# A change to a kernel

A Trainium2 kernel in raw Bass. Each change is traced through the code before it is run; then its result is given, and at the end why.

## The inputs

From the reference program:

~~~python
D_MODEL = 1024
BATCH = 1
SEQ = 1024
DEPTH = 2
CTX_LEN = 256
GRID_W = 64
HEAD_DIM = 64
A_Q_HEADS = 8
A_KV_HEADS = 2
A_GROUP = A_Q_HEADS // A_KV_HEADS
WINDOW = 128
ATTN_BLOCK = 128
ROPE_BASE = 10000.0
GLA_HEADS = 4
GLA_DK = 64
GLA_DV = 128
GLA_RANK = 16
GLA_TAU = 16.0
GLA_CHUNK = 64
A_Q_W = A_Q_HEADS * HEAD_DIM
A_KV_W = A_KV_HEADS * HEAD_DIM
GLA_K_W = GLA_HEADS * GLA_DK
GLA_V_W = GLA_HEADS * GLA_DV
EVEN_SPLITS = (A_Q_W, A_KV_W, A_KV_W, GLA_K_W, GLA_K_W, GLA_V_W, GLA_V_W, 2 * GLA_RANK)
EVEN_IN = sum(EVEN_SPLITS)
MIX_W = A_Q_W + GLA_V_W
CONV_W = 3
N_GROUPS = 4
EXPERTS_PER_GROUP = 8
N_EXPERTS = N_GROUPS * EXPERTS_PER_GROUP
TOP_K = 2
D_EXPERT = 512
MOE_BLOCK = 128
N_EVEN = (DEPTH + 1) // 2
N_ODD = DEPTH // 2
DEEPNORM_ALPHA = (2.0 * DEPTH) ** 0.25
DEEPNORM_BETA = (8.0 * DEPTH) ** -0.25
LN_EPS = 1e-5
RMS_EPS = 1e-6
kernel_name = 'hybrid_dit_swa_gla_shortconv_hmoe'
_drawn_inputs = setup_inputs
def setup_inputs(seed: int = 0) -> dict:
    key = jax.random.key(seed)
    ks = jax.random.split(key, 25)
    D = D_MODEL
    def nrm(k, shape, s):
        return jax.random.normal(k, shape, jnp.float32) * s
    return {
        'x': nrm(ks[0], (BATCH, SEQ, D), 1.0),
        'c': nrm(ks[1], (BATCH, D), 1.0),
        'ctx': nrm(ks[2], (BATCH, CTX_LEN, D), 1.0),
        'c_ctx': nrm(ks[3], (D,), 1.0),
        'w_in_even': nrm(ks[4], (N_EVEN, D, EVEN_IN), D ** -0.5),
        'w_out_even': nrm(ks[5], (N_EVEN, MIX_W, D), MIX_W ** -0.5 * DEEPNORM_BETA),
        'attn_sink': nrm(ks[6], (N_EVEN, A_Q_HEADS), 1.0),
        'gla_wa2': nrm(ks[7], (N_EVEN, 2, GLA_RANK, GLA_K_W), GLA_RANK ** -0.5),
        'gla_ba': nrm(ks[8], (N_EVEN, 2, GLA_K_W), 0.1),
        'gla_norm_w': 1.0 + nrm(ks[9], (N_EVEN, GLA_V_W), 0.02),
        'w_in_odd': nrm(ks[10], (N_ODD, D, 3 * D), D ** -0.5),
        'conv_w': nrm(ks[11], (N_ODD, CONV_W, D), CONV_W ** -0.5),
        'conv_b': nrm(ks[12], (N_ODD, D), 0.02),
        'w_out_odd': nrm(ks[13], (N_ODD, D, D), D ** -0.5 * DEEPNORM_BETA),
        'ada_w': nrm(ks[14], (DEPTH, D, 6 * D), 0.5 * D ** -0.5),
        'ada_b': nrm(ks[15], (DEPTH, 6 * D), 0.02),
        'ln_w': 1.0 + nrm(ks[16], (DEPTH, 2, D), 0.02),
        'ln_b': nrm(ks[17], (DEPTH, 2, D), 0.02),
        'router_wg': nrm(ks[18], (DEPTH, D, N_GROUPS), D ** -0.5),
        'router_bg': nrm(ks[19], (DEPTH, N_GROUPS), 0.01),
        'router_we': nrm(ks[20], (DEPTH, D, N_EXPERTS), D ** -0.5),
        'router_be': nrm(ks[21], (DEPTH, N_EXPERTS), 0.01),
        'moe_w1': nrm(ks[22], (DEPTH, N_EXPERTS, D, D_EXPERT), D ** -0.5),
        'moe_w3': nrm(ks[23], (DEPTH, N_EXPERTS, D, D_EXPERT), D ** -0.5),
        'moe_w2': nrm(ks[24], (DEPTH, N_EXPERTS, D_EXPERT, D), D_EXPERT ** -0.5 * DEEPNORM_BETA),
    }
def setup_inputs(seed=0):
    import zlib
    import numpy as np
    out = dict(_drawn_inputs(seed))
    spreads = {}
    factors = {'ctx': 7.578,
     'c_ctx': 4.34,
     'attn_sink': 64.0,
     'gla_wa2': 6.463,
     'gla_ba': 8.0,
     'gla_norm_w': 64.0,
     'conv_b': 21.867,
     'ada_b': 3.816,
     'router_bg': 58.212,
     'router_be': 56.04}
    for name, (base, spread) in spreads.items():
        noise = np.random.default_rng([zlib.crc32(name.encode()), seed]).standard_normal(out[name].shape)
        drawn = base * np.exp(spread * noise) if base else spread * noise
        out[name] = __import__('jax').numpy.asarray(drawn.astype(out[name].dtype))
    for name, factor in factors.items():
        out[name] = (out[name] * factor).astype(out[name].dtype)
    return out
~~~

## The kernel

This version passes the check below. Parts that the changes do not touch are left out, as marked.

~~~python
from contextlib import ExitStack
import numpy as np
import concourse.bass as bass
from concourse import mybir
D, SEQ, CTX, DEPTH = 1024, 1024, 256, 2
P = 128
NT, NTC = SEQ // P, (SEQ + CTX) // P
KC = D // P
EVEN_IN = 2336
Q0, K0, V0, GQ0, GK0, GV0, R0, G0 = 0, 512, 640, 768, 1024, 1280, 1792, 2304
HEADS, HD = 8, 64
GH, DV = 4, 128
NE, NG, DE = 32, 4, 512
# ... lines 14 to 32 left out
for _b in range(NB + 1):
    _new = [q for q in STEPS[_b] if FIRST[q] == _b] if _b < NB else []
    PIECES += [(m, h, q) for m in (0, 1) for h in range(2) for q in _new]
# ... lines 36 to 42 stand in the diff
SLOT_OF, BEFORE, LAST_IN, FILLS, _held = {}, {}, {}, [0] * SLOTS, []
for _n, _piece in enumerate(PIECES):
# ... lines 45 to 49 left out
    FILLS[_slot] += 1
    LAST_IN[_slot] = _piece
    _held = sorted(_held + [(freed(_piece), _n, _slot, _piece)])
# ... lines 53 to 59 stand in the diff
ROWS = 2 * SEQ
ALPHA = (2.0 * DEPTH) ** 0.25
# ... lines 62 to 71 left out
C_W = _n
C_FIRST = C_AT["pick"][1]
def constants():
    c = np.zeros((P, C_W), np.float32)
    def put(name, a):
        lo, hi = C_AT[name]
        c[:, lo:hi] = a
# ... lines 79 to 86 stand in the diff
    put("rest1", (same & (i[:, None] < i[None, :])) / 16.0)
    put("causal0", same & (i[:, None] <= i[None, :]))
    put("causal1", same & (i[:, None] >= i[None, :]))
# ... lines 90 to 118 left out
def program(nc, T, out):
    f32, i32, b16 = mybir.dt.float32, mybir.dt.int32, mybir.dt.bfloat16
    ALU, ACT, AX = mybir.AluOpType, mybir.ActivationFunctionType, mybir.AxisListType
    MUL, ADD, SUB, MAX, MIN = ALU.mult, ALU.add, ALU.subtract, ALU.max, ALU.min
    ctx = ExitStack()
    with ctx:
        sems = {}
        def S(name):
            if name not in sems:
                sems[name] = ctx.enter_context(nc.semaphore(name))
            return sems[name]
# ... lines 130 to 139 left out
            def wait(self):
                self.eng.wait_ge(self.sem, self.n)
        bigA = sb("bigA", [P, 24576])
        bigB = sb("bigB", [P, 10240])
        bigC = sb("bigC", [P, 8192])
        misc = sb("misc", [P, C_W + 512 + 512 + NTC * P])
        cst = misc[:, 0:C_W]
        gate = sb("gate", [P, 2, D])
        lnwb = sb("lnwb", [P, 2 * D])
        lnw, lnb = lnwb[:, 0:D], lnwb[:, D:]
# ... lines 150 to 158 left out
        def bank(b, n=1):
            return banks[b // 2][:, (b % 2) * 512:(b % 2 + n) * 512]
        def cc(name):
            lo, hi = C_AT[name]
            return cst[:, lo:hi]
        ident = cc("ident")
        def at(big, off, *shape):
            n = int(np.prod(shape))
            v = big[:, off:off + n]
            if len(shape) == 1:
                return v
            names = "abcd"[:len(shape)]
            return v.rearrange(f"p ({' '.join(names)}) -> p {' '.join(names)}", **dict(zip(names[1:], shape[1:])))
        def wide(ap, shape):
            return ap.to_broadcast(shape)
# ... lines 174 to 180 left out
        modc = col(32).rearrange("p (m k s) -> p m k s", m=2, k=KC)
        modx = col(80).rearrange("p (r k) -> p r k", k=KC)
        biasc = col(96).rearrange("p (l m k) -> p l m k", l=2, k=KC)
# ... lines 184 to 190 left out
        mv = col(4).rearrange("p (j s) -> p j s", j=2)
        sd, nm = (col(2) for _ in range(2))
        rs = col(NT)
# ... lines 194 to 206 left out
        y_dram = [nc.dram_tensor(f"y_rows{l}", [ROWS, D], f32, kind="Internal").ap() for l in range(DEPTH)]
        proj = at(bigA, 0, NTC, EVEN_IN)
# ... lines 209 to 217 stand in the diff
        gates_log = [at(bigC, 4096 + 512 * t, 512) for t in range(NT)] + [at(bigA, 23360 + 512 * t, 512) for t in range(2)]
        mixG = [lnwb[:, 1280:1792], at(bigC, 3584, 512), proj[:, 8, 0:512], at(bigA, 23360, 512), at(bigA, 23872, 512),
# ... lines 220 to 222 left out
        hh = at(bigC, 0, NT, D)
# ... lines 224 to 236 left out
        zt0, xin = [bigA[:, 14528:14528 + D], bigB[:, 3072:4096]], at(bigB, 0, 2, D)
# ... lines 238 to 243 left out
        def slot_space(n):
            if n == 18:
                return lnwb[:, :]
            if n >= 16:
# ... lines 248 to 253 stand in the diff
        def w2_at(n, k):
            return slot_at(n, k)
        w13_over = [at(bigA, 4096 * n, KC, 512) for n in range(2)]
# ... lines 257 to 270 left out
        zt1 = [bigA[:, 12288 + D * j:12288 + D * (j + 1)] for j in range(2)]
# ... lines 272 to 278 left out
        pick = route[:, 544:1056].rearrange("p (k t e) -> p k t e", k=2, t=NT)
# ... lines 280 to 324 left out
        def over_count(eng, l):
            eng.wait_ge(S("routed"), 8 * l + 8)
# ... lines 327 to 334 left out
                            block_(i, j)
        groups = [(0, 512), (512, 512), (2048, 288), (1536, 512), (1024, 512)]
# ... lines 337 to 344 stand in the diff
        lots_d = {41: (0, 5), 45: (5, NTC)}
        gate_order = [8, 9, 0, 7, 1, 6, 2, 5, 3, 4]
        def unit_cols(g, t):
            return groups[g] if t < NT else ctx_cols[g]
# ... lines 349 to 357 left out
        def mod_of(l, sub, s=0):
            if l == 0 and sub == 0:
                return modc[:, 0, :, s], modc[:, 1, :, s]
            r = 6 * l + 3 * sub - 2
            return modx[:, r], modx[:, r + 1]
# ... lines 363 to 370 left out
        def parts(ap):
            return [ap[:, k, :] for k in range(KC)]
# ... lines 373 to 394 left out
        def cols(ap, n=KC):
            return ap.rearrange("p (q k) -> p k q", k=n)
        @block.sync
        def _(sp):
            def load(dst, src, name, **how):
# ... lines 400 to 406 stand in the diff
            load(craw[:, 1, :], T["c_ctx"].rearrange("(p k) -> p k", k=KC), "cond_in")
# ... lines 408 to 443 stand in the diff
            for t in range(3, NTC):
                x_tile(t)
                for n in range(2 * t - 2, 2 * t):
                    ada_part(n)
            for n in range(2 * NTC - 2, 30):
                ada_part(n)
# ... lines 450 to 457 stand in the diff
            load(wa2x[0:16, 0:256], T["gla_wa2"][0, 0], "wa2_in")
            load(wa2x[16:32, 256:512], T["gla_wa2"][0, 1], "wa2_in")
            load(wa2x[32:33, :], T["gla_ba"][0].rearrange("(o d) n -> o (d n)", o=1), "wa2_in")
# ... lines 461 to 489 left out
            def piece(l, n):
                m, h, q = PIECES[n]
                if n >= SLOTS:
                    m_was, h_was, q_was = BEFORE[n]
                    if m_was < 2:
                        sp.wait_ge(S(f"h_mm{l}"), 4 * LAST[q_was] + 2 * m_was + h_was + 1)
                    else:
                        sp.wait_ge(S(f"y_mm{l}"), LAST[q_was] + 1)
                if n == SLOTS:
                    sp.wait_ge(S("routed"), 8 * l + 6)
                src = T[("moe_w1", "moe_w3", "moe_w2")[m]][l].rearrange("e (p h k) n -> p e h (k n)", p=P, h=2)[:, :, h]
                if q < FIXED:
                    src = src[:, q, :]
                else:
# ... lines 504 to 509 stand in the diff
                    b0, b1 = SLOT_BLOCKS[slot]
                    dst = bigA[:, D * b0:D * (b0 + 2)]
                    if b1 != b0 + 1:
                        dst, src = blocks[:, b0:b1 + 1:b1 - b0, :], src.rearrange("p (b n) -> p b n", b=2)
                load(dst, src, f"w_in_{slot}")
            def store(l, t):
                sp.wait_ge(S("ln"), 2 * l * NT + t + 1)
                sp.dma_start(h_dram[l][t * P:(t + 1) * P, :], hh[:, t]).then_inc(S("rows_out"), 16)
# ... lines 518 to 548 left out
            for l in range(DEPTH):
                if l:
                    for t in range(NT - 1):
                        store(1, t)
                        if t % 2:
# ... lines 554 to 573 stand in the diff
                        sp.wait_ge(S("routed"), 8 * l + 7)
# ... lines 575 to 588 left out
                for n, slot in enumerate(ROW_SLOTS):
                    last_use(slot)
                    dst = blocks[:, 12 + 2 * n:14 + 2 * n, :] if n < 2 else hh[:, 2 * n:2 * n + 2]
# ... lines 592 to 650 left out
        def _(pe):
            mm, tp = nc.tensor.matmul, nc.tensor.transpose
            def transposes(src, b, n=KC):
                for k in range(n):
                    last = tp(bank(b + k // 4)[:, (k % 4) * P:(k % 4 + 1) * P], cols(src, n)[:, k, :], ident)
                return last
            def fill(b, n):
# ... lines 658 to 717 stand in the diff
                at_ = lo - groups[g][0]
                if n == 0 or units[n - 1][0] != g:
                    pe.wait_ge(S(f"w_in{g % 2}"), 16 * (g // 2 + 1))
                if n < NT or t >= NT and g == 1:
                    u_ready(t)
                if n >= 3:
                    pe.wait_ge(S(evicted(n - 3)[0]), evicted(n - 3)[1])
                for k in range(KC):
                    if k == KC // 2 and 2 * n in sums_after:
                        partial_T(sums_after[2 * n])
                    last = mm(bank(n % 3)[:, 0:w], uT[:, k, t * P:(t + 1) * P], wring[:, g % 2, k, at_:at_ + w],
                              start=(k == 0), stop=(k == KC - 1))
                last.then_inc(S("proj_mm"), 1)
                if 2 * n + 1 in sums_after:
                    partial_T(sums_after[2 * n + 1])
# ... lines 733 to 744 left out
            def side(t):
# ... lines 746 to 753 left out
                if t < NT:
                    pe.wait_ge(S("rope"), t + 1)
                    for r in range(4):
                        for g in range(2):
                            mm(bank(b)[HD * g:HD * g + HD, r * P:(r + 1) * P],
                               proj[:, t, (4 * g + r) * HD:(4 * g + r + 1) * HD], ident, start=True, stop=True,
                               skip_group_check=True)
# ... lines 761 to 763 left out
                tp(bank(b + 1)[0:32, P:2 * P], proj[:, t, G0:G0 + 32], ident).then_inc(S("side_T"), 1)
            def decay_gates(lo, hi):
# ... lines 766 to 769 left out
                pe.wait_ge(S("k_ev"), NTC)
                if lo:
                    pe.wait_ge(S("gate_d"), lo)
# ... lines 773 to 799 stand in the diff
                    gate_rows(0, diag0[:, 0], 4)
                    gate_rows(1, diag0[:, 1], 6)
                if 0 <= n - side_from < NTC:
# ... lines 803 to 807 left out
            pe.wait_ge(S("gate_d"), NTC)
            def scores(p):
                n, r, keys, lo, hi = pair_at(p)
                parts = [(max(lo, 0), 256, keys[0][1]), (256, 512, NT)] + ([(512, 640, n + 1)] if hi == 640 else [])
                if p:
                    pe.wait_ge(S("s_ev"), 2 * p)
                for c0, c1, t in parts:
# ... lines 815 to 817 left out
                    for g in range(2):
                        last = mm(banks[g][:, c0:c1], proj[HD * g:HD * g + HD, n, r * P:(r + 1) * P],
                                  kT[HD * g:HD * g + HD, t:t + (c1 - c0) // P, :], start=True, stop=True,
                                  skip_group_check=True)
# ... lines 822 to 971 left out
                transposes((zt0, zt1)[l][t % 2], 6).then_inc(S("tile_T"), 1)
# ... lines 973 to 1232 left out
                transposes(hh[:, t], (2, 6)[t % 2]).then_inc(S("tile_T"), 1)
# ... lines 1234 to 1262 left out
        def _(act):
            A = Steps(act, "act_step")
            go = nc.scalar.activation
            def modulated(dst, b, mod, done, k0=0, k1=4):
                shift, scale = mod
                for k in range(k0, k1):
                    last = go(dst[k], bank(b + k // 4)[:, (k % 4) * P:(k % 4 + 1) * P], ACT.Identity,
                              bias=shift[:, k:k + 1], scale=scale[:, k:k + 1])
                last.then_inc(S(done), 1)
            def gate_row(n, j, b):
                act.wait_ge(S("gate_rows"), n + 1)
                dst = gate[:, j, :].rearrange("p (q k) -> p k q", k=KC)
# ... lines 1275 to 1303 stand in the diff
                    gate_row(1, 1, 6)
                if 0 <= n - side_from < NT:
                    t = n - side_from
                    act.wait_ge(S("side_T"), t + 1)
                    go(proj[:, t, 0:512], bank(4 + 2 * (t % 2)), ACT.Copy).then_inc(S("q_ev"), 1)
                if n == last_unit[3]:
                    for t in range(NT):
# ... lines 1311 to 1313 left out
                        go(r_gate, r_gate, ACT.Silu).then_inc(S("r_silu"), 1)
# ... lines 1315 to 1354 left out
            for slot in range(SLOTS_ALL):
# ... lines 1356 to 1374 left out
                if slot >= 6 and slot % 4 == 2:
# ... lines 1376 to 1379 left out
                    go(per_sum_rows, bank(7), ACT.Copy).then_inc(S("r_sb"), 1)
            act.wait_ge(S("ms_ok"), NT // 2)
            go(rms, ms, ACT.Sqrt, bias=epsc[:, 1:2], scale=1.0 / DV).then_inc(S("root"), 1)
            def ln(norm, t, src):
# ... lines 1384 to 1389 stand in the diff
                act.wait_ge(S("routed"), 8 * l + 1)
                go(g_exp, g_dif, ACT.Exp)
                go(ex, dlt, ACT.Exp).then_inc(S("route_a"), 1)
                def rows_T(b, j, at_=2, done=f"xT_ev{l}"):
                    act.wait_ge(S(f"x_T{l}"), b + 1)
                    modulated(parts(xT[:, j]), at_, mod_of(l, 1), done)
                def silu(b):
                    act.wait_ge(S(f"h_mm{l}"), 4 * b + 2)
                    go(sg, bank(0), ACT.Silu).then_inc(S(f"silu_a{l}"), 1)
                def gated(b):
                    act.wait_ge(S(f"g_T{l}"), b + 1)
                    go(gT[:, 0:2, :].rearrange("p k i -> p (k i)"), bank(4)[:, 0:256], ACT.Copy).then_inc(S(f"gT_ev{l}"), 1)
# ... lines 1402 to 1421 left out
            def router_rows(l, t):
                act.wait_ge(S("tile_T"), 2 * NT * l + t + 1)
                go(hT_run(l, t % 2, 0), bank(6), ACT.Copy).then_inc(S("tile_a"), 1)
            def mixed_T(t):
                act.wait_ge(S("mix_T"), t + 1)
                if t >= 2:
                    act.wait_ge(S("out_mm"), 2 * t - 2)
                go(mixT[:, t % 2].rearrange("p k i -> p (k i)"), bank(4), ACT.Copy).then_inc(S("mix_a"), 1)
            mixed_T(0)
            for t in range(NT):
                if t + 1 < NT:
# ... lines 1433 to 1441 stand in the diff
            def stream_T(t):
                act.wait_ge(S("tile_T"), NT + t + 1)
                modulated(parts(u1T[:, :, t * P:(t + 1) * P]), (2, 6)[t % 2], normed_mod(1), "tile_a")
# ... lines 1445 to 1452 left out
            def conv_copies(s):
# ... lines 1454 to 1461 left out
                go(part2[s % 2], bank(SUM_BANK[s % 2]), ACT.Copy).then_inc(S("conv_a"), 1)
# ... lines 1463 to 1465 left out
                go(part5, bank(CROSS_BANK[s % 2]), ACT.Copy).then_inc(S("conv_a"), 1)
                if m != 2:
# ... lines 1468 to 1470 left out
                    go(conv_dst(s, 1, 0), by_tile(bank(SUM_BANK[s % 2])), ACT.Copy).then_inc(S("conv_a"), 1)
            for s in range(len(SETS)):
                conv_copies(s)
# ... lines 1474 to 1482 stand in the diff
        @block.vector
        def _(dve):
# ... lines 1485 to 1490 left out
            def modulated(dst, b, mod, done):
                shift, scale = mod
                for k in range(4, KC):
                    last = v.tensor_scalar(dst[k], bank(b + 1)[:, (k - 4) * P:(k - 3) * P],
                                           scale[:, k:k + 1], shift[:, k:k + 1], MUL, ADD)
                last.then_inc(S(done), 1)
# ... lines 1497 to 1500 left out
            dve.wait_ge(S("cond_a"), 1)
            V(v.tensor_scalar(condx, condx, 1.0, None, ADD))
            V.wait()
            V(v.reciprocal(condx, condx))
# ... lines 1505 to 1527 stand in the diff
                for n in range(4):
                    dve.wait_ge(S(f"ada_in{n}"), 16 * (r + 2))
                    for k in range(2 * n, 2 * n + 2):
                        part = ada_ring[n][:, k % 2, :]
# ... lines 1532 to 1536 left out
                    v.sem_inc(S("ada_use"), 1)
                    if r and n % 2:
                        vector_sum(2 * (r - 1) + n // 2)
                v.sem_inc(S("acc_ok"), 1)
# ... lines 1541 to 1547 stand in the diff
                V(v.tensor_scalar(modx[:, r], modx[:, r], 1.0, None, ADD))
            gate_diag(diag0[:, 0], 0)
# ... lines 1550 to 1568 left out
            def side_out(t):
                b = 5 + 2 * (t % 2)
                dve.wait_ge(S("side_T"), t + 1)
                if t < NT:
# ... lines 1573 to 1579 stand in the diff
                v.tensor_copy(first_b[:, :, d], cc(name)[:, 0:NT])
            for n, (g, t) in enumerate(units):
                if not by_act(n):
                    lo, w = unit_cols(g, t)
                    dve.wait_ge(S("proj_mm"), n + 1)
# ... lines 1585 to 1597 left out
            def score_max(p, g):
# ... lines 1599 to 1603 left out
                v.tensor_tensor_reduce(out=sc[:, p % 3, g, lo:hi], in0=banks[g][:, lo:hi], in1=cc("mask")[:, lo:hi],
                                       scale=-HD ** -0.5, scalar=nsink[:, 4 * g + r:4 * g + r + 1], op0=ADD, op1=MIN,
# ... lines 1606 to 1711 left out
            for i, (l, sub) in enumerate(((0, 1), (1, 0), (1, 1))):
                shift, scale = mod_of(l, sub)
# ... lines 1714 to 1721 left out
            def ln_stats(norm, t):
                if t >= 2:
                    dve.wait_ge(S("nrm"), NT * norm + t - 1)
                V.wait()
                v.bn_aggr(mv[:, t % 2, :], bn6[:, 0, :]).then_inc(S("var"), 1)
            def ln_scale(norm, t):
                j = t % 2
                dve.wait_ge(S("root"), NT * norm + t + 2)
                V(v.reciprocal(rs[:, t:t + 1], sd[:, j:j + 1]))
# ... lines 1731 to 1736 stand in the diff
                    dve.wait_ge(S("nrm"), 2 * l * NT + t - 1)
                    dve.wait_ge(S("tile_T"), 2 * l * NT + t - 1)
                for n in range(2):
                    part = slice(n * 512, (n + 1) * 512)
                    dve.wait_ge(S("out_mm"), 2 * (l * NT + t) + n + 1)
# ... lines 1742 to 1807 left out
                v.sem_inc(S("routed"), 1)
# ... lines 1809 to 1844 left out
                v.tensor_scalar(first_tok, first_row, 1, None, ALU.arith_shift_right).then_inc(S("routed"), 1)
# ... lines 1846 to 1887 left out
                v.tensor_copy(order[0:1, :], bank(5)[0:1, 0:NE]).then_inc(S("routed"), 1)
# ... lines 1889 to 1912 left out
                v.tensor_scalar(tok, rows_of, 1, None, ALU.arith_shift_right).then_inc(S("routed"), 1)
# ... lines 1914 to 1923 left out
                v.tensor_copy(ov[0:1, OVER + 1:OVER + 2], incl[0:1, NE - 1:NE]).then_inc(S("routed"), 1)
# ... lines 1925 to 1986 left out
                v.tensor_tensor(hh[:, t], hh[:, t], lnb, ADD).then_inc(S("ln"), 1)
            def router_rows(l, t):
                dve.wait_ge(S("tile_T"), 2 * NT * l + t + 1)
                if l == 0 and t % 2:
                    v.tensor_copy(bigA[:, 16064:16320], bank(7)[:, 0:256])
                    v.tensor_copy(bigA[:, 16864:17120], bank(7)[:, 256:512]).then_inc(S("tile_d"), 1)
                else:
                    v.tensor_copy(hT_run(l, t % 2, 1), bank(7)).then_inc(S("tile_d"), 1)
            def router_columns(l):
                shift, scale = (wide(c.unsqueeze(2), [P, KC, NG + NE]) for c in normed_mod(2 * l))
# ... lines 1997 to 2005 left out
            def router_centred(l):
# ... lines 2007 to 2011 left out
                v.sem_inc(S("dve_table"), 1)
            for t in range(NT):
# ... lines 2014 to 2017 left out
                if t:
                    router_rows(0, t - 1)
                dve.wait_ge(S(f"x_in{t % 2}"), 16 * (t // 2 + 5 - t % 2))
                residual(0, t, zt0, xin[:, t % 2])
# ... lines 2022 to 2030 stand in the diff
                modulated(parts(u1T[:, :, t * P:(t + 1) * P]), (2, 6)[t % 2], normed_mod(1), "tile_d")
# ... lines 2032 to 2074 left out
            def conv_set(s):
# ... lines 2076 to 2097 left out
                if m == 2:
                    dve.wait_ge(*made(s, 4))
                    dst = conv_dst(s, 1, 0)
# ... lines 2101 to 2114 left out
            for t in range(NT):
# ... lines 2116 to 2119 left out
                if t:
                    router_rows(1, t - 1)
                residual(1, t, zt1, hh[:, t])
# ... lines 2123 to 2131 stand in the diff
                if t >= 2:
                    affine(1, t - 2)
# ... lines 2134 to 2136 left out
        def _(pool):
# ... lines 2138 to 2195 left out
                pool.tensor_tensor(hh[:, t], hh[:, t], lnb, ADD).then_inc(S("ln"), 1)
            def moe(l):
# ... lines 2198 to 2228 left out
                def block_of(i, n):
# ... lines 2230 to 2233 left out
                    pool.wait_ge(S(f"x_T{l}"), b + 1)
# ... lines 2235 to 2239 left out
                    scatter(j, sidx[:, j:j + 1], f"y_over{l}")
                    pool.wait_ge(S(f"xg_in{l}_{j}"), 16 * (OVER_TURN // 2 * i + (NB + n) // 2 + 2))
# ... lines 2242 to 2248 stand in the diff
                w = wc[s % 2]
                pool.wait_ge(*conv_loaded(s))
                G(pool.tensor_tensor(wc_s1[s % 2], w[:, 0:4, P:], w[:, 4:, P:], ADD))
                G.wait()
                pool.tensor_tensor(w[:, 0:4, P:], w[:, 0:4, 0:P], w[:, 0:4, P:], SUB).then_inc(S("w_sum"), 1)
            def weight_sums_late(s):
# ... lines 2255 to 2257 left out
                pool.tensor_tensor(w[:, 0:4, 0:P], wc_s1[s % 2], w[:, 0:4, 0:P], SUB).then_inc(S("w_sum"), 1)
# ... lines 2259 to 2261 left out
            def token_sums(t):
# ... lines 2263 to 2275 left out
                pool.sem_inc(S("u_sums"), 1)
            weight_sums(0)
            for t in range(4, NT - 1):
                token_sums(t)
            weight_sums_late(0)
# ... lines 2281 to 2287 stand in the diff
            for t in range(NT - 1):
                pool.wait_ge(S("nrm"), 3 * NT + t + 1)
                pool.tensor_tensor(hh[:, t], hh[:, t], lnw, MUL).then_inc(S("scaled"), 1)
# ... lines 2291 to 2294 left out
def kernel(**inputs):
# ... lines 2296 to 2298 left out
    arrays, T = {}, {}
    tables = {"const_f": constants(), "const_i": row_numbers(), "const_t": np.full((TABLE * P, 1), ROWS, np.int32)}
    for name in _INS + list(tables):
        a = np.ascontiguousarray(inputs[name] if name in inputs else tables[name])
        arrays[f"in_{name}"] = a
        T[name] = nc.dram_tensor(f"in_{name}", a.shape, mybir.dt.from_np(a.dtype), kind="ExternalInput").ap()
# ... lines 2305 to 2308 left out
~~~

## The check

Each version is built for the chip and then run in the instruction-level simulator with its race detector on. The run must end, and the outputs must be finite and agree with the reference within bounds. A version can fail by a data race, a semaphore race, a deadlock, NaN or inf, wrong values, a read of memory that it has not written, or a refusal by the build. The simulator fills memory that was never written with NaN and refuses most reads of bytes that still belong to an earlier tile.

## Change 1, to the kernel above

~~~diff
--- before.py
+++ after.py
@@ -36,7 +36,7 @@
     if _b:
         PIECES += [(2, h, q) for h in range(2) for q in STEPS[_b - 1] if FIRST[q] == _b - 1]
 PIECES.sort(key=lambda piece: 0 if piece[2] in STEPS[0] else 1 if piece[2] < FIXED and piece[0] < 2 else 2)
-SLOTS = 19
+SLOTS = 20
 def freed(piece):
     m, h, q = piece
     return (LAST[q], 2 * m + h) if m < 2 else (LAST[q] + (LAST[q] > 0), 4)
@@ -53,7 +53,7 @@
 ROW_SLOTS = (9, 11, 14, 15)
 ROW_LOADS = [int(n <= 8 or n in ROW_SLOTS) for n in range(SLOTS)]
 def filled(slot, l, turn):
-    return 16 * ((FILLS[slot] + ROW_LOADS[slot]) * l + turn + 1)
+    return (32 if slot == SLOTS - 1 else 16) * ((FILLS[slot] + ROW_LOADS[slot]) * l + turn + 1)
 WEIGHTS_OUT, WEIGHTS_IN, SHARE_STEP = 24, 30, 8
 OVER, OVER_TURN = 24, 6
 TABLE = NB + OVER + 4
@@ -79,8 +79,9 @@
     i = np.arange(P)
     same = (i[:, None] // 64) == (i[None, :] // 64)
     put("ident", np.eye(P))
-    n, s, j = i // 32, i % 32, np.arange(8)
-    put("pick", (n[:, None] % 2 == j // 2) & (s[:, None] == j % 2))
+    n, s = i // 32, i % 32
+    h, j = np.repeat(np.arange(2), 4), np.tile(np.arange(4), 2)
+    put("pick", (n[:, None] == 2 * (j // 2) + h) & (s[:, None] == j % 2))
     put("tri0", (same & (i[:, None] <= i[None, :])) / 16.0)
     put("tri1", (same & (i[:, None] >= i[None, :])) / 16.0)
     put("rest0", (same & (i[:, None] > i[None, :])) / 16.0)
@@ -209,9 +210,8 @@
         uT = at(bigB, 0, KC, NTC * P)
         wring = at(bigC, 0, 2, KC, 512)
         cond = normw[:, 0:256].rearrange("p (k s) -> p k s", s=32)
-        ada_first = at(bigA, 0, 2, 4, KC // 2, 512)
-        mrow = lnwb[:, 0:1024].rearrange("p (h n) -> p h n", h=2)
-        first_bias = bigC[0:1, 4096:4096 + 2 * D]
+        ada_first = at(bigA, 0, KC, 2 * D)
+        mrow = lnwb[:, 0:512]
         acc = lnwb[:, :].rearrange("p (j n) -> p j n", j=2)
         xring = [bigA[:, o:o + D] for o in (8 * EVEN_IN + 768, 9 * EVEN_IN + 768, 10 * EVEN_IN)]
         ada_ring = [proj[:, 2 * j:2 * j + 2, 1024:2048] for j in range(4)]
@@ -248,6 +248,8 @@
                 return misc[:, C_AT["tri0"][0] + 2048 * (n - 16):C_AT["tri0"][0] + 2048 * (n - 15)]
             return bigC[:, 2048 * (n - 12):2048 * (n - 11)]
         def slot_at(n, q):
+            if n == SLOTS - 1:
+                return bigB[:, 9216:10240] if q else gate[:, 0, :]
             return slot_space(n)[:, D * q:D * (q + 1)] if n >= 12 else blocks[:, SLOT_BLOCKS[n][q], :]
         def w13_at(n, k):
             return slot_at(n, k // 2)[:, 512 * (k % 2):512 * (k % 2) + 512]
@@ -337,8 +339,7 @@
         ctx_cols = [None, (512, 256), (2304, 32), (1536, 256), (1024, 512)]
         units = [(g, t) for g in range(5) for t in range(NTC) if t < NT or g]
         last_unit = {g: max(n for n, u in enumerate(units) if u[0] == g) for g in range(5)}
-        HALVED = 3
-        sums_after = {7 + 3 * (i // 2) + i % 2 + (i >= 16): i for i in range(20)}
+        sums_after = {8 + 3 * (i // 2) + i % 2: i for i in range(20)}
         gates_after, shared_from = 22, 24
         side_from = 26
         lots = {38: (0, 5), 42: (5, NTC)}
@@ -400,7 +401,7 @@
                 sp.dma_start(dst, src, **how).then_inc(S(name), 16)
             def x_tile(t):
                 if t >= 3:
-                    sp.wait_ge(S("u_T"), t + 1)
+                    sp.wait_ge(S("u_T"), t - 2)
                 src = T["x"][0, t * P:(t + 1) * P, :] if t < NT else T["ctx"][0, (t - NT) * P:(t - NT + 1) * P, :]
                 load(xring[t % 3], src, f"x_in{t % 3}")
             load(craw[:, 0, :], T["c"].rearrange("o (p k) -> (o p) k", k=KC), "cond_in")
@@ -408,36 +409,29 @@
             def ada_bias(l):
                 return T["ada_b"][l].rearrange("(m p k) -> p m k", m=6, k=KC)
             ada_k = [T["ada_w"][l].rearrange("(p k) n -> p k n", k=KC) for l in range(DEPTH)]
-            load(first_bias, T["ada_b"][0:1, 0:2 * D], "cond_in")
-            def first_part(h, n):
-                k, m = 4 * (n // 2), n % 2
-                load(ada_first[:, h, n], ada_k[0][:, k:k + 4, D * m + 512 * h:D * m + 512 * h + 512],
-                     f"ada_half{n % 2}" if h else f"ada_in{n}")
-            def w_in(g, k0=0, k1=KC):
+            for n in range(4):
+                if n == 3:
+                    x_tile(0)
+                load(ada_first[:, 2 * n:2 * n + 2, :], ada_k[0][:, 2 * n:2 * n + 2, 0:2 * D], f"ada_in{n}")
+                if n == 0:
+                    load(cst[:, 0:C_FIRST], T["const_f"][:, 0:C_FIRST], "const_in")
+                    load(biasc[:, 0, 0:2], ada_bias(0)[:, 0:2], "bias_in")
+            def w_in(g):
                 lo, w = groups[g]
                 if g >= 2:
                     sp.wait_ge(S("proj_mm"), last_unit[g - 2] + 1)
-                load(wring[:, g % 2, k0:k1, 0:w], T["w_in_even"][0].rearrange("(k p) n -> p k n", k=KC)[:, k0:k1, lo:lo + w],
-                     "w_half" if k1 < KC else f"w_in{g % 2}")
-            for n in range(4):
-                if n == 3:
-                    x_tile(0)
-                first_part(0, n)
+                load(wring[:, g % 2, :, 0:w], T["w_in_even"][0].rearrange("(p k) n -> p k n", k=KC)[:, :, lo:lo + w],
+                     f"w_in{g % 2}")
+            def ada_part(n):
                 if n == 0:
-                    load(cst[:, 0:C_FIRST], T["const_f"][:, 0:C_FIRST], "const_in")
-            w_in(0, 0, KC // 2)
-            x_tile(1)
-            x_tile(2)
-            for n in range(4):
-                first_part(1, n)
-            w_in(0, KC // 2, KC)
-            def ada_part(n):
-                if n < 2:
-                    sp.wait_ge(S("ada_mm"), 1 + 2 * n)
+                    sp.wait_ge(S("ada_mm"), 1)
                 if n >= 4:
                     sp.wait_ge(S("ada_use"), n - 3)
                 l, m, k = (n // 4 + 2) // 6, (n // 4 + 2) % 6, 2 * (n % 4)
                 load(ada_ring[n % 4], ada_k[l][:, k:k + 2, m * D:(m + 1) * D], f"ada_in{n % 4}")
+            w_in(0)
+            x_tile(1)
+            x_tile(2)
             for n in range(4):
                 ada_part(n)
             w_in(1)
@@ -450,8 +444,8 @@
             w_in(2)
             for n in range(30, 40):
                 ada_part(n)
-            load(biasc[:, 0, 2:], ada_bias(0)[:, 2:], "const_in")
-            load(biasc[:, 1], ada_bias(1), "const_in")
+            load(biasc[:, 0, 2:], ada_bias(0)[:, 2:], "bias_in")
+            load(biasc[:, 1], ada_bias(1), "bias_in")
             load(cst[:, C_FIRST:], T["const_f"][:, C_FIRST:], "const_in")
             w_in(3)
             sp.wait_ge(S("dve_step"), 1)
@@ -504,6 +498,10 @@
                     e = sp.value_load(order[0:1, q:q + 1], min_val=0, max_val=NE - 1)
                     src = src[:, bass.ds(e, 1), :].squeeze(1)
                 slot = SLOT_OF[m, h, q][0]
+                if slot == SLOTS - 1:
+                    for i in range(2):
+                        load(slot_at(slot, i), src[:, D * i:D * (i + 1)], f"w_in_{slot}")
+                    return
                 if slot >= 12:
                     dst = slot_space(slot)
                 else:
@@ -554,20 +552,25 @@
                             sp.wait_ge(S("out_mm"), 2 * (NT + t + 1))
                             piece(1, 5 + t // 2)
                             piece_in_rows(1, 12 + t // 2)
-                sp.wait_ge(S("nrm"), (2 * l + 1) * NT)
-                for n in ((5, 6), (8, 9))[l]:
+                sp.wait_ge(S("out_mm"), 2 * NT * (l + 1))
+                for n in ((5, 6, 7, 8, 9), (8,))[l]:
                     piece(l, n)
+                sp.wait_ge(S("tile_T"), (2 * l + 1) * NT)
+                if l == 0:
+                    piece(l, 17)
                 store(l, NT - 1)
-                for n in ((7, 8, 9, 18), (18,))[l]:
-                    piece(l, n)
+                if l:
+                    piece(l, 9)
+                piece(l, 18)
                 if l == 0:
                     sp.wait_ge(S("route_mm"), 9 * l + 3)
                     piece(l, 10)
-                    piece(l, 17)
                 sp.wait_ge(S(f"xg_in{l}_0"), 16)
                 sp.wait_ge(S("route_mm"), 9 * l + 3)
                 piece(l, 11)
                 piece_in_rows(l, 15)
+                sp.wait_ge(S("routed"), 8 * l + 6)
+                piece(l, 19)
                 for n in range(SLOTS, len(PIECES)):
                     piece(l, n)
                     if n == WEIGHTS_OUT:
@@ -658,60 +661,29 @@
                 for _ in range(n):
                     mm(bank(b), cc("ones"), cst[:, 0:512], start=True, stop=True, skip_group_check=True)
             pe.wait_ge(S("cond_ok"), 1)
+            for k in range(KC):
+                if k % 2 == 0:
+                    pe.wait_ge(S(f"ada_in{k // 2}"), 16)
+                for n in range(4):
+                    last = mm(bank(0)[32 * n:32 * n + 32, :], cond[:, k, :], ada_first[:, k, n * 512:(n + 1) * 512],
+                              start=(k == 0), stop=(k == KC - 1))
+            last.then_inc(S("ada_mm"), 1)
             pe.wait_ge(S("const_in"), 16)
-            pe.wait_ge(S("cond_in"), 48)
-            def first_rows(h, q0, q1):
-                if h and q0 == 0:
-                    pe.wait_ge(S("cond_a"), 2)
-                for m in range(2 if q0 == 0 else 0):
-                    mm(bank(3)[32 * m:32 * m + 32, :], cc("ones")[0:1, 0:32], first_bias[:, m * D + 512 * h:m * D + 512 * h + 512],
-                       start=True, stop=False, skip_group_check=True)
-                for q in range(q0, q1):
-                    m = q % 2
-                    pe.wait_ge(S(f"ada_half{q % 2}" if h else f"ada_in{q}"), 32 if h else 16)
-                    for k in range(4 * (q // 2), 4 * (q // 2) + 4):
-                        n = 2 * (k % 2) + m
-                        last = mm(bank(3)[32 * n:32 * n + 32, :], cond[:, k, :], ada_first[:, h, q, k % 4, :],
-                                  start=(k == 1), stop=(k >= KC - 2), skip_group_check=True)
-                if q1 == 4:
-                    last.then_inc(S("ada_mm"), 1)
-            def first_columns(h):
-                pe.wait_ge(S("cond_a"), 2 + h)
-                for k in range(4):
-                    last = mm(bank(7)[:, 16 * h + 4 * k:16 * h + 4 * k + 4], mrow[:, h, k * P:(k + 1) * P], cc("pick")[:, 0:4],
-                              start=True, stop=True, skip_group_check=True)
-                last.then_inc(S("ada_mm"), 1)
-            def u_ready(t, h=1):
-                if t >= HALVED:
-                    pe.wait_ge(S("u_ev"), 2 * t - 2)
-                elif t == 1:
-                    pe.wait_ge(S("u_ev"), h + 1)
-                else:
-                    pe.wait_ge(S("u_ev_d"), 2 * h + t // 2 + 1)
-            def x_T_half(t, h):
-                if h == 0:
-                    pe.wait_ge(S(f"x_in{t}"), 16)
-                else:
-                    u_ready(t, 0)
-                for k in range(4):
-                    last = tp(bank(4 + t)[:, k * P:(k + 1) * P], xring[t][:, (4 * h + k) * P:(4 * h + k + 1) * P], ident)
-                last.then_inc(S("u_T"), 1)
+            pe.wait_ge(S("cond_a"), 2)
+            for k in range(KC):
+                for h in range(2):
+                    last = mm(bank(1)[64 * h:64 * h + 64, 4 * k:4 * k + 4], cols(mrow)[:, k, :], cc("pick")[:, 4 * h:4 * h + 4],
+                              start=True, stop=True)
+            last.then_inc(S("ada_mm"), 1)
+            def u_ready(t):
+                pe.wait_ge(S("u_ev"), t + 1 if t < 2 else 2 * t)
+                if t < 2:
+                    pe.wait_ge(S("u_ev_d"), t + 1)
             def x_T(t):
                 pe.wait_ge(S(f"x_in{t % 3}"), 16 * (t // 3 + 1))
-                u_ready(max(t - 2, HALVED - 1))
-                for k in range(KC):
-                    last = tp(bank(4 + 2 * (t % 2) + k // 4)[:, (k % 4) * P:(k % 4 + 1) * P], xring[t % 3][:, k * P:(k + 1) * P], ident)
-                last.then_inc(S("u_T"), 1)
-            def unit_half(t, h):
-                if t == 0:
-                    pe.wait_ge(S("w_in0" if h else "w_half"), 16)
-                u_ready(t, h)
-                lo, w = unit_cols(0, t)
-                for k in range(4 * h, 4 * h + 4):
-                    last = mm(bank(t)[:, 0:w], uT[:, k, t * P:(t + 1) * P], wring[:, 0, k, 0:w], start=(k == 0), stop=(k == KC - 1),
-                              skip_group_check=True)
-                if h:
-                    last.then_inc(S("proj_mm"), 1)
+                if t >= 2:
+                    u_ready(t - 2)
+                transposes(xring[t % 3], 4 + 2 * (t % 2)).then_inc(S("u_T"), 1)
             def unit(n):
                 g, t = units[n]
                 lo, w = unit_cols(g, t)
@@ -773,27 +745,10 @@
                 for n in range(lo, hi):
                     mm(bank(3 + n - lo), lowT[0:33, gate_order[n], :], wa2x[:, :], start=True, stop=True)\
                         .then_inc(S("gate_mm"), 1)
-            first_rows(0, 0, 4)
-            x_T_half(0, 0)
-            first_columns(0)
-            unit_half(0, 0)
-            first_rows(1, 0, 2)
-            x_T_half(1, 0)
-            unit_half(1, 0)
-            first_rows(1, 2, 4)
-            x_T_half(2, 0)
-            x_T_half(0, 1)
-            x_T_half(1, 1)
-            first_columns(1)
-            unit_half(2, 0)
-            x_T_half(2, 1)
-            unit_half(0, 1)
-            unit_half(1, 1)
-            x_T(HALVED)
-            unit_half(2, 1)
-            for n in range(HALVED - 1, len(units)):
-                if n >= HALVED:
-                    unit(n)
+            x_T(0)
+            x_T(1)
+            for n in range(len(units)):
+                unit(n)
                 if n + 2 < NTC:
                     x_T(n + 2)
                 if n == gates_after:
@@ -1275,29 +1230,25 @@
                 for h in range(2):
                     last = go(dst[:, 4 * h:4 * h + 4, :], bank(b + h).rearrange("p (k q) -> p k q", k=4), ACT.Copy)
                 last.then_inc(S("gate_ev"), 1)
-            act.wait_ge(S("cond_in"), 48)
+            act.wait_ge(S("cond_in"), 32)
             go(condx, craw, ACT.Exp, scale=-1.0).then_inc(S("cond_a"), 1)
-            for h in range(2):
-                act.wait_ge(S("ada_mm"), 1 + 2 * h)
-                go(mrow[:, h], bank(3), ACT.Copy).then_inc(S("cond_a"), 1)
-                act.wait_ge(S("cond_ok"), 2 + h)
-                shift, scale = mod_of(0, 0)
-                act.wait_ge(S("u_T"), HALVED * h + 2)
-                for k in range(4):
-                    last = go(uT[:, 4 * h + k, P:2 * P], bank(5)[:, k * P:(k + 1) * P], ACT.Identity,
-                              bias=shift[:, 4 * h + k:4 * h + k + 1], scale=scale[:, 4 * h + k:4 * h + k + 1])
-                last.then_inc(S("u_ev"), 1)
+            act.wait_ge(S("ada_mm"), 1)
+            go(mrow, bank(0), ACT.Copy).then_inc(S("cond_a"), 1)
+            act.wait_ge(S("cond_ok"), 2)
             def u_tile(t):
-                act.wait_ge(S("u_T"), t + 1 + HALVED)
+                act.wait_ge(S("u_T"), t + 1)
                 dst, mod = parts(uT[:, :, t * P:(t + 1) * P]), mod_of(0, 0, int(t >= NT))
                 modulated(dst, 4 + 2 * (t % 2), mod, "u_ev")
-                modulated(dst, 4 + 2 * (t % 2), mod, "u_ev", 4, KC)
+                if t >= 2:
+                    modulated(dst, 4 + 2 * (t % 2), mod, "u_ev", 4, KC)
+            u_tile(0)
+            u_tile(1)
             for n, (g, t) in enumerate(units):
                 if by_act(n):
                     lo, w = unit_cols(g, t)
                     act.wait_ge(S("proj_mm"), n + 1)
                     go(proj[:, t, lo:lo + w], bank(n % 3)[:, 0:w], ACT.Copy).then_inc(S("proj_a"), 1)
-                if HALVED <= n + 2 < NTC:
+                if n + 2 < NTC:
                     u_tile(n + 2)
                 if n == gates_after:
                     gate_row(0, 0, 4)
@@ -1384,6 +1335,8 @@
                 j, n = t % 2, NT * norm + t
                 act.wait_ge(S("var"), n + 1)
                 go(sd[:, j:j + 1], mv[:, j, 1:2], ACT.Sqrt, bias=epsc[:, 0:1]).then_inc(S("root"), 1)
+                if norm % 2 == 0 and t == NT - 1:
+                    return
                 act.wait_ge(S("nmr"), n + 1)
                 go(hh[:, t], src, ACT.Identity, bias=nm[:, j:j + 1], scale=rs[:, t:t + 1]).then_inc(S("nrm"), 1)
             def moe(l):
@@ -1433,9 +1386,8 @@
                     mixed_T(t + 1)
                 if t:
                     router_rows(0, t - 1)
-                if t == NT - 1:
-                    router_rows(0, t)
                 ln(0, t, zt0[t % 2])
+            router_rows(0, NT - 1)
             moe(0)
             def combined(l, t):
                 ln(2 * l + 1, t, banks[(2, 0)[t % 2]][:, :])
@@ -1474,9 +1426,8 @@
             for t in range(NT):
                 if t:
                     router_rows(1, t - 1)
-                if t == NT - 1:
-                    router_rows(1, t)
                 ln(2, t, zt1[t % 2])
+            router_rows(1, NT - 1)
             moe(1)
             for t in range(NT):
                 combined(1, t)
@@ -1505,23 +1456,19 @@
             V.wait()
             v.tensor_tensor(cond[:, :, 0:2].rearrange("p k s -> p s k"), craw, condx, MUL).then_inc(S("cond_ok"), 1)
             dve.wait_ge(S("cond_ok"), 1)
-            for h in range(2):
-                dve.wait_ge(S("ada_mm"), 2 + 2 * h)
-                part = bank(7)[:, 16 * h:16 * h + 16].rearrange("p (k m s) -> p m k s", m=2, s=2)
-                for j in range(2):
-                    V(v.tensor_scalar(modc[:, j, 4 * h:4 * h + 4], part[:, j], float(j), None, ADD))
-                V.wait()
-                v.sem_inc(S("cond_ok"), 1)
-                shift, scale = mod_of(0, 0)
-                for t in (0, 2):
-                    dve.wait_ge(S("u_T"), HALVED * h + t + 1)
-                    for k in range(4):
-                        last = v.tensor_scalar(uT[:, 4 * h + k, t * P:(t + 1) * P], bank(4 + t)[:, k * P:(k + 1) * P],
-                                               scale[:, 4 * h + k:4 * h + k + 1], shift[:, 4 * h + k:4 * h + k + 1], MUL, ADD)
-                    last.then_inc(S("u_ev_d"), 1)
+            dve.wait_ge(S("bias_in"), 16)
+            dve.wait_ge(S("ada_mm"), 2)
+            for j in range(2):
+                V(v.scalar_tensor_tensor(modc[:, j], bank(1)[:, 0:32].rearrange("p (k m s) -> p m k s", m=2, s=2)[:, j], float(j),
+                                         wide(biasc[:, 0, j].unsqueeze(2), [P, KC, 2]), ADD, ADD))
+            V.wait()
+            v.sem_inc(S("cond_ok"), 1)
+            for t in range(2):
+                dve.wait_ge(S("u_T"), t + 1)
+                modulated(parts(uT[:, :, t * P:(t + 1) * P]), 4 + 2 * (t % 2), mod_of(0, 0), "u_ev_d")
             sums = modx[:, :, :].rearrange("p r k -> p (r k)")
             def vector_sum(i):
-                dve.wait_ge(S("ada_mm"), i + 5)
+                dve.wait_ge(S("ada_mm"), i + 3)
                 v.tensor_reduce(sums[:, 4 * i:4 * i + 4], bank(3).rearrange("p (k i) -> p k i", k=4), AX.X, ADD)\
                     .then_inc(S("sum_ev"), 1)
             for r in range(10):
@@ -1541,7 +1488,7 @@
             vector_sum(18)
             vector_sum(19)
             dve.wait_ge(S("sum_ev"), 20)
-            dve.wait_ge(S("const_in"), 64)
+            dve.wait_ge(S("bias_in"), 48)
             V(v.tensor_tensor(sums, sums, biasc[:, :, :, :].rearrange("p l m k -> p (l m k)")[:, 16:96], ADD))
             V.wait()
             for r in (2, 5, 8):
@@ -1573,7 +1520,7 @@
                     v.tensor_scalar(proj[:, t, GQ0:GQ0 + 256], bank(b)[:, 256:512], GLA_SCALE, None, MUL)
                 v.tensor_copy(kT[:, t, :], bank(b)[:, 0:P])
                 v.tensor_copy(lowT[0:32, t, :], bank(b)[0:32, P:2 * P]).then_inc(S("k_ev"), 1)
-            dve.wait_ge(S("const_in"), 64)
+            dve.wait_ge(S("const_in"), 32)
             v.tensor_copy(strict_b[:, :], cc("strict"))
             v.tensor_copy(ones_b[:, :], cc("ones"))
             for d, name in enumerate(("rown_hi", "rown_lo")):
@@ -1731,6 +1678,16 @@
                 V.wait()
                 v.scalar_tensor_tensor(nm[:, j:j + 1], mv[:, j, 0:1], -1.0, rs[:, t:t + 1], MUL, MUL)\
                     .then_inc(S("nmr"), 1)
+            def last_row(l, z):
+                t, j = NT - 1, (NT - 1) % 2
+                dve.wait_ge(S("root"), NT * 2 * l + t + 2)
+                v.reciprocal(rs[:, t:t + 1], sd[:, j:j + 1]).then_inc(S("nmr"), 1)
+                dve.wait_ge(S("ln_in"), 32 * (2 * l + 1))
+                v.scalar_tensor_tensor(hh[:, t], z, mv[:, j, 0:1], lnw, SUB, MUL).then_inc(S("nrm"), 1)
+                dve.wait_ge(S("nmr"), NT * 2 * l + t + 1)
+                dve.wait_ge(S("nrm"), NT * 2 * l + t + 1)
+                dve.wait_ge(S("ln"), NT * 2 * l + t)
+                v.scalar_tensor_tensor(hh[:, t], hh[:, t], rs[:, t:t + 1], lnb, MUL, ADD).then_inc(S("ln"), 1)
             def residual(l, t, z, x):
                 j = t % 2
                 if t >= 2:
@@ -2022,9 +1979,11 @@
                 if t == 0:
                     router_columns(0)
                 ln_stats(0, t)
-                ln_scale(0, t)
+                if t < NT - 1:
+                    ln_scale(0, t)
+            router_rows(0, NT - 1)
+            last_row(0, zt0[(NT - 1) % 2])
             count(4, SEL)
-            router_rows(0, NT - 1)
             moe(0)
             def stream_T(t):
                 dve.wait_ge(S("tile_T"), NT + t + 1)
@@ -2123,9 +2082,11 @@
                 if t == 0:
                     router_columns(1)
                 ln_stats(2, t)
-                ln_scale(2, t)
+                if t < NT - 1:
+                    ln_scale(2, t)
+            router_rows(1, NT - 1)
+            last_row(1, zt1[(NT - 1) % 2])
             count(4, SEL)
-            router_rows(1, NT - 1)
             moe(1)
             for t in range(NT):
                 combined(1, t)
@@ -2242,7 +2203,7 @@
                     pool.wait_ge(S(f"y_over{l}"), 16 * (b + 1 - NB))
                     pool.sem_inc(S(f"over_step{l}"), 1)
                 run_over(pool, n_over, block_of)
-            for t in range(NT):
+            for t in range(NT - 1):
                 ln(0, t)
             moe(0)
             def weight_sums(s):
@@ -2281,7 +2242,7 @@
             for s in range(1, len(SETS)):
                 weight_sums(s)
                 weight_sums_late(s)
-            for t in range(NT):
+            for t in range(NT - 1):
                 ln(1, t)
             moe(1)
             pool.wait_ge(S("ln_in"), 128)
~~~

### Trace

1. Hunks in the diff's order.
- `SLOTS` goes 19 to 20, and `filled` counts 32 per fill for slot 19.
- `pick` is re-indexed by (h, j).
- `ada_first` becomes bigA [KC, 2048], `mrow` becomes lnwb 0:512, and `first_bias` goes.
- `slot_at(19, q)` is `gate[:, 0, :]` or bigB 9216:10240.
- `sums_after` starts at 8, and `x_tile` waits `u_T >= t - 2`.
- SP start: `(p k)` weight layout, `bias_in` in place of part of `const_in`, `cond_in` two loads.
- `piece` loads slot 19 with two DMAs. Pieces 5 to 9, 17 and 19 move.
- PE start: banks 0, 1, 4 to 7 replace the halved scheme. ACT and DVE follow.
- `last_row` moves row 7 of norms 0 and 2 to DVE. Pool handles rows 0 to 6.

2. Does the conditioning still compute the same columns? Row group n of bank 0 holds columns 512n..512n+511. `cols(mrow)[:, k, :]` takes column 8q+k for q in 0..63. For half h, `pick[:, 4h:4h+4]` selects n = 2m+h and s. The result lands on partition 64h+q, column 4k+2m+s, that is channel 8(64h+q)+k. That is `(p k)`, the same layout as `ada_bias`, and DVE reads it as `"p (k m s) -> p m k s"`. The scale gets `float(j)` = 1 and the bias.

3. Does the projection match? `transposes` uses `cols(src)`, so chunk k, partition q is channel 8q+k. `w_in` is now `"(p k) n -> p k n"`. Both sides changed together, so the contraction agrees.

4. Accumulation in bank 0: four groups run interleaved, `start=(k == 0)`, on partitions 32n. The Trainium skill's PSUM page says a first matmul clears bits per bank and written quadrant, so groups in different quadrants do not disturb each other. In bank 1 nothing accumulates, each being start and stop.

5. Bank reuse. Unit 0 writes bank 0 after PE's `cond_a >= 2`, which follows ACT's copy of bank 0. Unit 1 writes bank 1 after `u_ready(1)`; `u_ev` needs ACT past `cond_ok >= 2`, which follows DVE's read of bank 1. x tiles 0 and 1 use banks 4/5 and 6/7. ACT reads 4 and 6 and DVE reads 5 and 7, and `x_T(2)` waits `u_ev >= 1` and `u_ev_d >= 1`.

6. Counts. `u_ev` is 1, 2 after tiles 0, 1, then two per tile: 4 after tile 2, 18 after tile 9. `u_ready` asks `2 * t`, which agrees. `u_T` is one per tile, so `x_tile(3)` waits 1, `x_T(0)`. `ada_mm` is 1, 2, then partials, and `vector_sum(i)` waits i+3. `cond_in` 32, `bias_in` 16 then 48 and `const_in` 16 then 32 match the printed loads.

7. Can the start deadlock? `x_tile(9)` follows `ada_part(15)`, which needs `ada_use >= 12`, hence `vector_sum(2)`: key 11, unit 5. Before unit 5 PE needs x tile 6, behind `ada_part(9)`: `ada_use >= 6`, needing no partial beyond what is done. `w_in(2)` follows `ada_part(29)`, `ada_use >= 26`, hence `vector_sum(9)`, key 21, unit 10, inside group 1. Sum 19 falls in unit 18, after `w_in(2)`, and `ada_part(39)` needs sums only up to unit 14. No cycle.

8. Space overlaps. `ada_first` takes bigA 0..16383, and xring starts at 19456. `ada_ring` overwrites it only after `ada_mm >= 1`. `acc` overlaps `mrow`, but DVE has waited `ada_mm >= 2`, after PE's read of `mrow`.

9. `last_row` arithmetic: (z - mean)·lnw, then ·rs + lnb, equals the former result. Both instructions take two tensors with a per-partition scalar, all in SBUF, which is legal. `rs` is guarded by `nmr >= 8`, the intermediate `hh` by `nrm >= 8`, `mv` through `root >= 9`, and lnwb by `ln_in >= 32` (l=0) or 96 (l=1).

10. Can two engines' increments confuse `nrm`? ACT issues row 6's `nrm` before row 7's `root`. The Trainium skill's PSUM page calls the ScalarE queue strict FIFO, and DVE adds its `nrm` only after `root` reaches 9. So count 7 is ACT's and 8 DVE's. `ln` is likewise ordered: DVE waits 7 from Pool before adding 8.

11. ACT's `return` comes after the Sqrt, so `root` still rises, and no one waits for a missing `nmr` consumer. `router_rows(0, NT - 1)` now follows that Sqrt on ACT. Its `var` comes from DVE before DVE's own `router_rows`, so no cycle.

12. Moved weight loads. Pieces 5 to 9 at l=0 follow `out_mm >= 16`, which by itself does not prove that ACT has read row 6 of `zt0[0]` (bigA 14528..15551, blocks 14, 15). `ROW_SLOTS` with `blocks[:, 12 + 2 * n:...]` suggests slot 9 holds blocks 12, 13 and slot 11 blocks 14, 15. Piece 11 stays behind `xg_in` and `route_mm`. At l=1 `zt1` is blocks 12, 13, and `piece(l, 9)` now follows `store`, which waits `ln >= 24`. Slot 18 (lnwb) also follows `store`, so DVE's lnw and lnb reads are done.

13. Piece 17 at l=0 now waits only `tile_T >= 8`. Its region is misc beyond `tri0`. Its later tenants, if any, are in left-out lines.

14. Slot 19. Two DMAs of 16 per fill and a wait of 32 per turn agree, and `ROW_LOADS[19]` is 0. The halves match `w13_at`'s k//2 and 2048 columns. Piece 19 waits `routed >= 8l + 6` and follows the DVE residuals, the likely readers of `gate[:, 0]`. The refill of that gate for layer 1 and the later tenants of bigB 9216:10240 are in left-out lines.

15. No printed line yields a fault; counts, layouts and waits were altered on both sides together. The riskiest new access is slot 19 in `gate[:, 0]`, held by `sp.wait_ge(S("routed"), 8 * l + 6)`, with piece 17's earlier load next. If something fails, a data race over those regions is likeliest. The forecast is a pass.

Verdict before the run: it passes the check (chance of passing: 68 in 100).

### Result

The version passed the check. It also gave the right result on a Trainium2 chip.

## Why change 1 passed

A near version deadlocked:

~~~text
DeadlockException: Deadlock detected!
simulate(): machine quiescent with 54 timeline(s) still parked — deadlock:
  core 0 I-16004: parked on SemWait { wait: SyncWait { sync_type: semaphore, id: 153, ant_name: Some("routed"), wait_mode: sem_ge_imm, wait_value: Some(1), wait_reg: None }, receive_overhead_ns: 8 }
  core 0 I-18611: parked on SemWait { wait: SyncWait { sync_type: semaphore, id: 251, ant_name: Some("sd"), wait_mode: sem_ge_imm, wait_value: Some(8), wait_reg: None }, receive_overhead_ns: 7 }
[cut]
~~~

From that version to this one:

~~~diff
--- before.py
+++ after.py
@@ -1681,5 +1681,5 @@
             def last_row(l, z):
                 t, j = NT - 1, (NT - 1) % 2
-                dve.wait_ge(S("sd"), NT * 2 * l + t + 1)
+                dve.wait_ge(S("root"), NT * 2 * l + t + 2)
                 v.reciprocal(rs[:, t:t + 1], sd[:, j:j + 1]).then_inc(S("nmr"), 1)
                 dve.wait_ge(S("ln_in"), 32 * (2 * l + 1))
~~~

The easiest place to break is `last_row`, where DVE takes over row 7 of norms 0 and 2. It must not read `sd` before ACT's Sqrt has written it, and `dve.wait_ge(S("root"), NT * 2 * l + t + 2)` ensures that. ACT raises `root` once at `go(rms, ms, ACT.Sqrt, ...)` and then once per row in `ln`. Row 7 of norm 0 is therefore increment 1 + 8 = 9, and row 7 of norm 2 is 1 + 16 + 8 = 25. The wait asks for exactly 9 and 25, and the `return` in `ln` comes after the increment.

The near version waited on `S("sd")` for `NT * 2 * l + t + 1`, which is 8 at l = 0. This matches the message's `"sd"` with `Some(8)`. `S` creates a semaphore for any name it is given, so `sd`, the name of a buffer, gave a valid semaphore that no printed line increments.

DVE then never reaches its first `routed` increment. The wait parked on `routed` for 1 is likely ACT's `act.wait_ge(S("routed"), 8 * l + 1)`; the message does not name the engine. The rule comes from the code and the message: a wait needs an increment of that same semaphore.

The trace in hindsight. The forecast was right. Steps 9 and 10 came nearest to the deciding line: they name `root >= 9` as the guard on `mv` and order `nrm` by it. Neither counts how `root` reaches 9: one from the `rms` Sqrt plus eight from `ln`. Nor do they check 25 for the second layer. Both recount correctly. 

Step 12 guessed the blocks of slots 9 and 11 from `ROW_SLOTS`. Steps 13 and 14 rested on left-out lines for the later tenants of slot 17 and of bigB 9216:10240 and for the gate's refill. The pass in the simulator with its race detector settles those doubts for the simulator, and the right result on a Trainium2 chip agrees. Step 15 ranked slot 19 as the riskiest access, while the near version failed at `last_row`.

To carry over. When a row's work moves to another engine in a raw kernel whose `S(name)` creates semaphores on demand, find the `then_inc` under the exact name of each new wait. Count every earlier increment, including ones from other stages, up to the awaited value for each layer.
